# A change to a kernel

A Trainium2 kernel in Tile. Each change is traced through the code before it is run; then its result is given, and at the end why.

## The inputs

From the reference program:

~~~python
D_MODEL = 1024
BATCH = 1
SEQ = 512
DEPTH = 2
CHUNK = 64
D_CONV = D_MODEL // 4
CONV_WIDTH = 31
SB_HEAD_DIM = 64
D_SB = D_MODEL // 2
N_SB_HEADS = D_SB // SB_HEAD_DIM
RET_HEAD_DIM = 64
D_RET = D_MODEL // 4
N_RET_HEADS = D_RET // RET_HEAD_DIM
D_MIX = D_CONV + D_SB + D_RET
D_IN_PROJ = 2 * D_CONV + 3 * D_SB + 4 * D_RET
D_FF = ((8 * D_MODEL // 3 + 127) // 128) * 128
Q_BLOCK = 128
ROPE_BASE = 10000.0
EPS = 1e-6
DEPTH_2 = 1
MLA_WIDTH = D_MODEL // 2
MLA_V_DIM = 64
MLA_HEADS = MLA_WIDTH // MLA_V_DIM
MLA_QK_NOPE = 64
MLA_QK_ROPE = 32
MLA_Q_RANK = D_MODEL // 4
MLA_KV_RANK = D_MODEL // 8
ROPE_THETA = 10000.0
GDN_WIDTH = D_MODEL // 4
GDN_HEAD_DIM = 64
GDN_HEADS = GDN_WIDTH // GDN_HEAD_DIM
GDN_CONV = 4
POOL_WIDTH = D_MODEL - MLA_WIDTH - GDN_WIDTH
POOL_WINDOWS = (2, 4, 8, 16)
POOL_GROUPS = 4
POOL_GROUP_DIM = POOL_WIDTH // POOL_GROUPS
MIX_WIDTH = MLA_WIDTH + GDN_WIDTH + POOL_WIDTH
IN_PROJ_DIM = sum(IN_SIZES)
N_GROUPS = 4
EXPERTS_PER_GROUP = 8
def setup_inputs(seed=0):
    out = dict(first_inputs(seed))
    for name, value in second_inputs(seed + 1).items():
        if name != "x":
            out[name + "_2"] = value
    return out
def setup_inputs(seed=0):
    import zlib
    import numpy as np
    out = dict(_drawn_inputs(seed))
    spreads = {}
    factors = {'ffn1_norm': 2.707,
     'conv_ln_g': 4.112,
     'conv_ln_b': 4.161,
     'ret_norm_g': 4.755,
     'ffn2_norm': 3.888,
     'mla_q_norm_2': 8.0,
     'mla_kv_norm_2': 6.815,
     'gdn_out_norm_2': 17.42,
     'pool_scale_2': 9.701,
     'router_b_group_2': 26.716,
     'router_b_expert_2': 6.724}
    for name, (base, spread) in spreads.items():
        noise = np.random.default_rng([zlib.crc32(name.encode()), seed]).standard_normal(out[name].shape)
        drawn = base * np.exp(spread * noise) if base else spread * noise
        out[name] = __import__('jax').numpy.asarray(drawn.astype(out[name].dtype))
    for name, factor in factors.items():
        out[name] = (out[name] * factor).astype(out[name].dtype)
    return out
~~~

## The kernel

This version passes the check below. Parts that the changes do not touch are left out, as marked.

~~~python
import math
from contextlib import ExitStack
import numpy as np
import concourse.bass as bass
import concourse.tile as tile
from concourse import mybir
F32 = mybir.dt.float32
F32R = mybir.dt.float32r
I32 = mybir.dt.int32
BF16 = mybir.dt.bfloat16
AF = mybir.ActivationFunctionType
ALU = mybir.AluOpType
AX = mybir.AxisListType
PSUM = bass.MemoryType.PSUM
ALPHA = 2.0 ** 0.25
S, D, FF = 512, 1024, 2816
KT = D // 128
NJ = FF // 128
CHUNKS = [(0, 6), (6, 6), (12, 6), (18, 4)]
EPS, LN_EPS = 1e-6, 1e-5
NRAW, NRAW2 = 14, 1
W2RAW, T1BUFS, WBUFS = 2, 2, 5
ORDER = [(e + d, i) for e in range(33) for d, r in ((0, range(4)), (-1, range(4, 6))) if 0 <= e + d < 32 for i in r]
def pack_cols(w, cols):
    return np.ascontiguousarray(w[:, cols].reshape(-1, 128, len(cols)).transpose(1, 0, 2)).reshape(128, -1)
def prep(inp):
# ... lines 27 to 93 left out
    o["small2"] = np.ascontiguousarray(np.concatenate([
        gc, col(b["mla_q_norm"][0], 2), col(b["mla_kv_norm"][0], 1), col(b["pool_scale"][0], 2),
        col(np.tile(b["gdn_out_norm"][0], 2), 1), row(b["gdn_a_log"][0]), row(b["gdn_dt_bias"][0])], axis=1))
# ... lines 97 to 139 left out
    m, same = q, q // 64 == k // 64
# ... lines 141 to 153 left out
class Build:
    def __init__(self, ctx, tc, I, out, stop=None, start=None):
        self.start = start
        self.ctx, self.tc, self.nc, self.I, self.out, self.stop = ctx, tc, tc.nc, I, out, stop
        self.n, self.nload, self.raws = 0, 0, []
        ec = ctx.enter_context
        self.const = ec(tc.tile_pool(name="const", bufs=1))
        self.xp = ec(tc.tile_pool(name="xp", bufs=1))
    marks = []
    def mark(self, s):
        self.marks.append((self.n, s))
    def uid(self, s):
        self.n += 1
        return f"{s}_{self.n}"
    def wtile(self, src, width):
        nc = self.nc
        raw = self.wp.tile([128, 2048], F32, tag="raw", name=self.uid("raw"))
        hi = self.wp.tile([128, 2048], F32R, tag="whi", name=self.uid("whi"))
        lo = self.wp.tile([128, 2048], F32R, tag="wlo", name=self.uid("wlo"))
        nc.sync.dma_start(raw[:, :width], src)
        nc.scalar.activation(hi[:, :width], raw[:, :width], AF.Copy)
        nc.vector.tensor_tensor(lo[:, :width], raw[:, :width], hi[:, :width], op=ALU.subtract)
        return hi, lo
    def mm3(self, ps, wh, wl, xh, xl, start, stop):
        mm = self.nc.tensor.matmul
        mm(ps, wh, xh, start=start, stop=False)
        mm(ps, wh, xl, start=False, stop=False)
        mm(ps, wl, xh, start=False, stop=stop)
    def setup(self):
        nc, I = self.nc, self.I
        self.x = []
        for kt in range(KT):
            t = self.xp.tile([128, S], F32, tag="x", name=f"x{kt}", bufs=8)
            nc.sync.dma_start(t, I["xT"][:, kt * S:(kt + 1) * S])
            self.x.append(t)
        self.g = self.const.tile([128, 56], F32, name="norm_g")
        nc.sync.dma_start(self.g, I["norm_g"])
        self.ones = self.const.tile([128, 128], F32, name="ones")
        nc.vector.memset(self.ones, 1.0)
        c = self.const.tile([128, 256], F32, name="c128")
        nc.sync.dma_start(c, I["c128"][:, 0:256])
        self.ident, self.bones = c[:, 0:128], c[:, 128:256]
        self.sbmask_b, self.mmask_b, self.ident_b = (self.const.tile([128, 128], BF16, name=n) for n in ("sbmask", "mmask", "ident_b"))
        with self.tc.tile_pool(name="masks", bufs=1) as p:
# ... lines 198 to 201 left out
        self.mod = self.const.tile([128, 48], F32, name="mod")
        self.dram = self.ctx.enter_context(self.tc.tile_pool(name="dram", bufs=1, space=bass.MemoryType.DRAM))
        self.modd = self.dram.tile([48, 128], F32, name="modd")
        self.yd = self.dram.tile([48 * 64, D], F32, name="yd")
        self.bmod = self.const.tile([128, 48], F32, name="bmod")
        nc.sync.dma_start(self.bmod, I["b_mod"])
        self.eps = self.const.tile([128, 1], F32, name="eps")
        nc.vector.memset(self.eps, EPS)
    def setup2(self):
        nc, I = self.nc, self.I
        self.const2 = self.ctx.enter_context(self.tc.tile_pool(name="const2", bufs=1, reuse_waits="tile"))
        self.lneps = self.const2.tile([128, 1], F32, name="lneps")
        nc.vector.memset(self.lneps, LN_EPS)
        self.ones_b = self.const2.tile([128, 128], BF16, name="ones_b")
        nc.gpsimd.memset(self.ones_b, 1.0)
        self.tri_b = self.const2.tile([128, 128], BF16, name="tri_b")
        c = self.const2.tile([128, 255], F32, name="crt")
# ... lines 219 to 222 left out
        tile = lambda n, w, dt=F32: self.const2.tile([128, w], dt, name=n)
# ... lines 224 to 226 left out
    def rms_split(self, ni, fp):
# ... lines 228 to 230 left out
        for kt in range(KT):
            x, g = self.x[kt], self.g[:, ni * KT + kt:ni * KT + kt + 1]
            h = self.rp.tile([128, S], F32R, tag="xg", name=self.uid("xh"))
            lo = self.rp.tile([128, S], F32R, tag="xg", name=self.uid("xl"))
# ... lines 235 to 238 left out
            sq = fp.tile([128, S], F32, tag="t0", name=self.uid("sq"))
# ... lines 240 to 242 left out
            else:
                n = fp.tile([128, S], F32, tag="t1", name=self.uid("ssq"))
                nc.gpsimd.tensor_tensor(n, ssq, sq, op=ALU.add)
                ssq = n
        tot = self.ps.tile([128, S], F32, tag="o", name=self.uid("tot"), bufs=1)
        nc.tensor.matmul(tot, self.ones, ssq, start=True, stop=True)
        r = fp.tile([128, S], F32, tag="r", name=self.uid("r"), bufs=1)
        self.rsqrt(r, tot, 1.0 / D, self.eps, EPS, fp)
        return xh, xl, r
    def rsqrt(self, r, src, scale, eps_ap, eps, fp, tags=("t2", "t3"), tb=1):
        nc, shape = self.nc, list(r.shape)
        std = fp.tile(shape, F32, tag=tags[0], name=self.uid("std"), bufs=tb)
        nc.scalar.activation(std, src, AF.Sqrt, bias=eps_ap[:shape[0]], scale=scale)
        y = fp.tile(shape, F32, tag=tags[1], name=self.uid("y"), bufs=tb)
        nc.vector.tensor_scalar(y, src, scale, eps, op0=ALU.mult, op1=ALU.add)
        r0 = std
        nc.vector.reciprocal(r0, std)
        nc.vector.tensor_tensor(y, y, r0, op=ALU.mult)
        nc.vector.tensor_tensor(y, y, r0, op=ALU.mult)
        nc.vector.tensor_scalar(y, y, -0.5, 1.5, op0=ALU.mult, op1=ALU.add)
        nc.vector.tensor_tensor(r, r0, y, op=ALU.mult)
    def ffn(self, fi, ni):
        nc, tc, I = self.nc, self.tc, self.I
        with tc.tile_pool(name=self.uid("ffn"), bufs=2, reuse_waits="tile") as fp:
            xh, xl, r = self.rms_split(ni, fp)
            acts = {}
            def up(j):
                wh, wl = self.wtile(I["ffn_win"][fi, j], 2048)
                gp = self.ps.tile([128, S], F32, tag="mm", name=self.uid("gp"))
                up_ = self.ps.tile([128, S], F32, tag="mm", name=self.uid("up"))
# ... lines 273 to 276 left out
                gs = fp.tile([128, S], F32, tag="t0", name=self.uid("gs"))
                nc.vector.tensor_tensor(gs, gp, r, op=ALU.mult)
                s = fp.tile([128, S], F32, tag="t1", name=self.uid("s"))
                nc.scalar.activation(s, gs, AF.Silu)
                us = fp.tile([128, S], F32, tag="us", name=self.uid("us"))
                nc.vector.tensor_tensor(us, up_, r, op=ALU.mult)
                a = fp.tile([128, S], F32, tag="av", name=self.uid("a"))
                nc.vector.tensor_tensor(a, s, us, op=ALU.mult)
                acts[j] = self.split(a)
            def down(ci):
                j0, n = CHUNKS[ci]
                for mp in range(4):
                    src = I["ffn_wo6"][fi, ci * 4 + mp] if n == 6 else I["ffn_wo4"][fi, mp]
                    wh, wl = self.wtile(src, n * 256)
                    for q in range(2):
                        p = self.ps.tile([128, S], F32, tag="mm", name=self.uid("dp"))
                        for i in range(n):
                            c = slice(i * 256 + q * 128, i * 256 + q * 128 + 128)
                            ah, al = acts[j0 + i]
                            self.mm3(p, wh[:, c], wl[:, c], ah, al, i == 0, i == n - 1)
                        x = self.x[mp * 2 + q]
                        nc.vector.scalar_tensor_tensor(x, p, 0.5, x, op0=ALU.mult, op1=ALU.add)
# ... lines 299 to 307 left out
    def split(self, a):
        nc = self.nc
        h = self.rp.tile([128, S], F32R, tag="a", name=self.uid("ah"))
        lo = self.rp.tile([128, S], F32R, tag="a", name=self.uid("al"))
        nc.scalar.activation(h, a, AF.Copy)
        nc.vector.tensor_tensor(lo, a, h, op=ALU.subtract)
        return h, lo
    def load(self, pool, tag, shape, src, **kw):
        t = pool.tile(shape, F32, tag=tag, name=self.uid(tag), **kw)
        self.nc.sync.dma_start(t, src)
        return t
    def proj(self, src, xh, xl, order=range(KT)):
        wh, wl = self.wtile(src, 2048)
        out = [self.ps.tile([128, S], F32, tag="mm", name=self.uid("pj")) for _ in range(2)]
        for kt in range(KT):
            for q in range(2):
                c = slice(kt * 256 + q * 128, kt * 256 + q * 128 + 128)
                self.mm3(out[q], wh[:, c], wl[:, c], xh[kt], xl[kt], kt == 0, kt == KT - 1)
        return out
    def split_ps(self, p):
        nc = self.nc
        h = self.rp.tile([128, S], F32R, tag="a", name=self.uid("yh"))
        lo = self.rp.tile([128, S], F32R, tag="a", name=self.uid("yl"))
        nc.scalar.activation(h, p, AF.Copy)
        nc.vector.tensor_tensor(lo, p, h, op=ALU.subtract)
        return h, lo
    def mixer(self, l, ni):
        nc, tc, I, ps = self.nc, self.tc, self.I, self.ps
        mm, V, A, G = nc.tensor.matmul, nc.vector, nc.scalar, nc.gpsimd
        with tc.tile_pool(name=self.uid("mix"), bufs=2, reuse_waits="tile") as fp:
            def T(tag, shape=(128, S), dt=F32, **kw):
                return fp.tile(list(shape), dt, tag=tag, name=self.uid(tag), **kw)
# ... lines 340 to 342 left out
            rt = ps.tile([128, 4], F32, tag="o", name=self.uid("rt"), bufs=1)
# ... lines 344 to 348 left out
            def qk(i):
                pq, pk = self.proj(I["mix_win"][l, i], xh, xl)
                q, k = T("q"), T("k")
                V.scalar_tensor_tensor(q, pq, 0.125, r, op0=ALU.mult, op1=ALU.mult)
                V.tensor_tensor(k, pk, r, op=ALU.mult)
                return q, k
            def vproj():
                out = [ps.tile([128, S], F32, tag="mm", name=self.uid("pv")) for _ in range(4)]
# ... lines 357 to 369 left out
            def rvproj():
                wh, wl = self.wtile(I["mix_win"][l, 10], 2048)
                v = T("rv", (128, 4 * 256), bufs=1)
                for t in range(4):
                    ts = slice(t * 128, t * 128 + 128)
                    p = ps.tile([128, 256], F32, tag="mm", name=self.uid("prv"))
# ... lines 376 to 382 left out
            UNITS = [u for b in range(2) for u in ([(b, 3, 0)], [(b, 2, 0), (b, 0, 384)], [(b, 1, 0)])]
            def sb_weights(q, k):
                ws = {}
                for unit in UNITS:
                    z = ps.tile([128, S], F32, tag="z", name=self.uid("z"), bufs=2)
# ... lines 388 to 405 left out
            TUNITS = [[(0, 0, 0)], [(0, 1, 0), (0, 3, 384)], [(1, 0, 0)], [(1, 1, 0), (1, 3, 384)], [(0, 2, 0), (1, 2, 256)]]
            RUNITS = [u for b in range(2) for u in ([(b, 0, 0)], [(b, 1, 0), (b, 3, 384)], [(b, 2, 0)])]
            def sb_pair(i, q, k, v):
                ws = sb_weights(q, k)
                o = ps.tile([128, S], F32, tag="o", name=self.uid("sbo"), bufs=1)
                seen = {0: 0, 1: 0}
                for unit in TUNITS:
                    p = ps.tile([128, S], F32, tag="wt", name=self.uid("wtp"), bufs=1)
# ... lines 414 to 426 left out
            def conv(ci):
                pa, pb = self.proj(I["mix_win"][l, 6 + ci], xh, xl)
                bs, sg, vp = T("t0"), T("t1"), T("vp", (128, S + 30))
                V.tensor_tensor(bs, pb, r, op=ALU.mult)
                A.activation(sg, bs, AF.Sigmoid)
                V.tensor_tensor(sg, sg, r, op=ALU.mult)
                G.memset(vp[:, 0:30], 0.0)
                V.tensor_tensor(vp[:, 30:], pa, sg, op=ALU.mult)
                acc = T("acc")
                return vp, acc
            def taps(ci, vp, acc, k0, k1):
                for k in range(k0, k1):
                    w = cw[:, ci * 31 + k:ci * 31 + k + 1]
                    if k == 0:
                        V.tensor_scalar(acc, vp[:, 0:S], w, cb[:, ci:ci + 1], op0=ALU.mult, op1=ALU.add)
                    else:
                        V.scalar_tensor_tensor(acc, vp[:, k:k + S], w, acc, op0=ALU.mult, op1=ALU.add)
            def conv_norm(acc):
                mu = ps.tile([128, S], F32, tag="o", name=self.uid("mu"), bufs=1)
# ... lines 446 to 452 left out
                var = ps.tile([128, S], F32, tag="o", name=self.uid("var"), bufs=1)
# ... lines 454 to 464 left out
            def rot(p, cs, sn, tag):
                x, w = T("t0"), T("t1")
                V.tensor_tensor(x, p, r, op=ALU.mult)
                for b in range(4):
                    d, s = b * 32, (b ^ 1) * 32
                    V.tensor_copy(w[d:d + 32], x[s:s + 32])
                V.tensor_tensor(w, w, sn, op=ALU.mult)
                V.tensor_tensor(x, x, cs, op=ALU.mult)
                o = T(tag)
                V.tensor_tensor(o, x, w, op=ALU.add)
                return o
            def ret_qk(i, cs, sn):
                pq, pk = self.proj(I["mix_win"][l, 8 + i], xh, xl)
                return rot(pq, cs, sn, "q"), rot(pk, cs, sn, "k")
            def ret_pair(i, q, k, v):
                dec = [self.load(fp, "dec", [128, S], I["decay"][2 * i + b]) for b in range(2)]
                o = ps.tile([128, S], F32, tag="o", name=self.uid("ro"), bufs=1)
                seen = {0: 0, 1: 0}
                for unit in RUNITS:
                    z = ps.tile([128, S], F32, tag="z", name=self.uid("rz"), bufs=2)
# ... lines 485 to 494 left out
                mu = ps.tile([128, S], F32, tag="o", name=self.uid("rmu"), bufs=1)
# ... lines 496 to 499 left out
                var = ps.tile([128, S], F32, tag="o", name=self.uid("rvar"), bufs=1)
# ... lines 501 to 505 left out
            def gate():
                out = []
                for p in self.proj(I["mix_win"][l, 11], xh, xl):
                    g, sg = T("acc"), T("t0")
                    V.tensor_tensor(g, p, r, op=ALU.mult)
                    A.activation(sg, g, AF.Sigmoid)
                    V.tensor_tensor(g, g, sg, op=ALU.mult)
                    out.append(g)
                return out
# ... lines 515 to 543 left out
            for mp in range(4):
                wh, wl = self.wtile(I["mix_wout"][l, mp], 2048)
                for q in range(2):
                    p = ps.tile([128, S], F32, tag="mm", name=self.uid("op"))
# ... lines 548 to 552 left out
    def mod_step(self, fp, i):
        nc = self.nc
        if i < 8:
            if i == 0:
                self.zero = fp.tile([128, D], F32, tag="zero", name="zero", bufs=1)
                nc.gpsimd.memset(self.zero, 0.0)
            nc.sync.dma_start(self.yd[2048 + i * 128:2048 + i * 128 + 128, :], self.zero)
        if i % 24 == 0:
            c = fp.tile([128, D], F32, tag="wm", name=self.uid("craw"), bufs=2)
            nc.sync.dma_start(c, self.I["c"].broadcast_to([128, D]))
            self.cact = fp.tile([128, D], F32, tag="cact", name=self.uid("cact"), bufs=1)
# ... lines 564 to 567 left out
    def mod_end(self):
        V = self.nc.vector
        V.tensor_tensor(self.mod, self.mod, self.bmod, op=ALU.add)
        for sec in (1, 2, 4, 5):
            m = self.mod[:, sec * 8:sec * 8 + 8]
            V.tensor_scalar(m, m, 1.0, None, op0=ALU.add)
        p = self.ps.tile([48, 128], F32, tag="wt", name="modT", bufs=1)
        self.nc.tensor.transpose(p, self.mod, self.ident)
        row = self.rp.tile([128, S], F32, tag="a", name="modrow")
        V.tensor_copy(row[0:48, 0:128], p)
        self.nc.sync.dma_start(self.modd, row[0:48, 0:128])
    def wsplit(self, src, hi, lo):
        raw = self.w2.tile([128, S], F32, tag="raw", name=self.uid("raw2"), bufs=W2RAW)
        self.nc.sync.dma_start(raw, src)
        self.nc.scalar.activation(hi, raw, AF.Copy)
        self.nc.vector.tensor_tensor(lo, raw, hi.bitcast(F32), op=ALU.subtract)
    def wtile2(self, src, width=1024):
        hi, lo = (self.w2.tile([128, 1024], F32R, tag=t, name=self.uid(t + "2")) for t in ("whi", "wlo"))
        for c in range(0, width, S):
            self.wsplit(src[:, c:c + S], hi[:, c:c + S], lo[:, c:c + S])
        return hi, lo
    def ytile(self, dt=F32R):
        return self.yp.tile([128, S], dt, tag="y", name=self.uid("y2"), bufs=28)
    def split2(self, src, scale=None, to=None):
        nc = self.nc
        h, lo = to or (self.ytile(), self.ytile())
        if scale is None:
            nc.scalar.activation(h, src, AF.Copy)
            nc.vector.tensor_tensor(lo, src, h.bitcast(F32), op=ALU.subtract)
        else:
            nc.scalar.activation(h, src, AF.Copy, scale=scale)
            nc.vector.scalar_tensor_tensor(lo, src, scale, h.bitcast(F32), op0=ALU.mult, op1=ALU.subtract)
        return h, lo
    def second(self):
        nc, tc, I = self.nc, self.tc, self.I
        mm, V, A, G = nc.tensor.matmul, nc.vector, nc.scalar, nc.gpsimd
        ec = self.ctx.enter_context
        TP = lambda name, **kw: tc.tile_pool(name=name, bufs=2, reuse_waits="tile", **kw)
# ... lines 606 to 608 left out
        ps = self.st2.enter_context(tc.tile_pool(name="ps2", bufs=1, space=PSUM, reuse_waits="tile"))
        ds = ExitStack()
        dp = ds.enter_context(TP("gdn"))
        def P(tag, shape=(128, S)):
            return ps.tile(list(shape), F32, tag=tag, name=self.uid("p" + tag), bufs=2)
        def T(tag, shape=(128, S), dt=F32, pool=dp, **kw):
            return pool.tile(list(shape), dt, tag=tag, name=self.uid(tag), **kw)
# ... lines 616 to 628 left out
        y = [None] * 8
        def token_rsqrt(ssq, scale, pool=dp):
            p, r4 = P("z", (128, 4)), T("r4", (128, 4))
            for t in range(4):
                mm(p[:, t:t + 1], ssq[:, t * 128:t * 128 + 128], self.ones[:, 0:1], start=True, stop=True)
            self.rsqrt(r4, p, scale, self.eps, EPS, pool, tags=("s8a", "s8b"), tb=2)
            b = P("z")
            for t in range(4):
                mm(b[:, t * 128:t * 128 + 128], r4[:, t:t + 1].to_broadcast([128, 128]), self.ident, start=True, stop=True)
            return r4, b
# ... lines 639 to 648 left out
        _, rb = token_rsqrt(ssq, 1.0 / D)
# ... lines 650 to 666 left out
        def proj(i):
            wh, wl = self.wtile2(I["win2"][i])
            p = P("mm")
            for kt in range(KT):
                c = slice(kt * 128, kt * 128 + 128)
                self.mm3(p, wh[:, c], wl[:, c], hh[kt], hl[kt], kt == 0, kt == KT - 1)
            return p
# ... lines 674 to 677 left out
        def cols4(t, i):
            v = t.rearrange("p (t i b) -> p t i b", t=4, i=2)[:, :, i, :]
            return v[:, :, :, None].to_broadcast([128, 4, 2, 64])
# ... lines 681 to 737 left out
            def feat(src, tag):
                pt = P("g")
                for t in range(4):
                    nc.tensor.transpose(pt[:, t * 128:t * 128 + 128], src[:, t * 128:t * 128 + 128], self.ident)
                d = T(tag)
                A.activation(d, pt, AF.Copy)
                return d
# ... lines 745 to 825 left out
        GT = lambda tag, shape=(128, S), **kw: T(tag, shape, pool=gp, **kw)
        state = [None]
        Q, AL, U, W, oh = {}, {}, {}, {}, {}
        def gdn_scores(t):
# ... lines 830 to 835 left out
            QK, AT = GT("QK"), GT("Y")
# ... lines 837 to 855 left out
        def gdn_level(t, l):
# ... lines 857 to 860 left out
            Y = GT("Y")
# ... lines 862 to 875 left out
        def gdn_solve(t):
            QK, H = Q[t], t // 2
# ... lines 878 to 880 left out
            UW = GT("UW")
# ... lines 882 to 891 left out
            MB = []
            for c in range(2):
# ... lines 894 to 899 left out
                M, B = GT("M", (64, 256)), GT("B", (64, 256))
# ... lines 901 to 907 left out
            for c in range(2):
                M, B = MB[c]
# ... lines 910 to 920 left out
            for n, (b, i) in enumerate(bi):
                rows = slice(64 * b, 64 * b + 64)
                mm(po[rows, hs(i)], u(n), QK[:, hs(n)], start=i == 0, stop=False, skip_group_check=True)
                for c in range(2):
                    if old[c] is not None:
                        mm(po[rows, i * 128 + c * 64:i * 128 + c * 64 + 64], old[c][:, h6(n)],
                           qp[:, n * 128 + c * 64:n * 128 + c * 64 + 64], start=False, stop=False, skip_group_check=True)
            for i in range(2):
                if t % 2 == 0:
                    oh[H, i] = GT("o", (128, 256))
                A.activation(oh[H, i][:, t % 2 * 128:t % 2 * 128 + 128], po[:, hs(i)], AF.Copy)
        def gdn_out(H):
            p = P("g", (128, 8))
            for i in range(2):
                sq = T("t0")[:, 0:256]
                A.activation(sq, oh[H, i], AF.Square)
                for j in range(2):
                    c = (i * 2 + j) * 2
                    mm(p[:, c:c + 2], sq[:, j * 128:j * 128 + 128], self.bones[:, 0:128:64], start=True, stop=True)
            rs = T("r8", (128, 8))
            self.rsqrt(rs, p, 1.0, self.eps, EPS, dp, tags=("s8a", "s8b"), tb=2)
            p = P("g")
            for c in range(4):
                for b in range(2):
                    mm(p[64 * b:64 * b + 64, c * 128:c * 128 + 128], rs[:, c * 2 + b:c * 2 + b + 1].to_broadcast([128, 64]),
                       self.ident, start=True, stop=True)
            hs2 = slice(H * 256, H * 256 + 256)
# ... lines 948 to 959 left out
        def gdn(H):
            t0 = 2 * H
            self.mark('scores')
            gdn_scores(t0)
            gdn_scores(t0 + 1)
            self.mark('levels')
            for l in range(1, 6):
                gdn_level(t0, l)
                gdn_level(t0 + 1, l)
            self.mark('solve')
            gdn_solve(t0)
            gdn_solve(t0 + 1)
# ... lines 972 to 988 left out
        wk = [fp.tile([128, S], F32R, tag=t, name=self.uid(t), bufs=1) for t in ("wkh", "wkl")]
        self.wsplit(I["w_ukv"][0], *wk)
        vt = []
        for t in range(4):
            p = P("mm")
            ts = slice(t * 128, t * 128 + 128)
            mm(p, ckv[0][:, ts], wv[0][:, 0:S], start=True, stop=False)
            mm(p, ckv[1][:, ts], wv[0][:, 0:S], start=False, stop=False)
            mm(p, ckv[0][:, ts], wv[1][:, 0:S], start=False, stop=True)
            v = self.ytile(F32)
            A.activation(v, p, AF.Copy, scale=rkvt[:, t:t + 1])
            vt.append(v)
        wq = [None]
        QU = {0: [[(0, 0), (1, 128)]], 1: [[(2, 0)], [(3, 0)]]}
        KU = {0: [[(0, 0), (1, 256)]], 1: [[(0, 0), (1, 256)], [(2, 0), (3, 256)]]}
        def mla_pair(hp, H):
            ws = {}
            nk, hs2 = 256 * (H + 1), slice(H * 256, H * 256 + 256)
            for b in range(2):
# ... lines 1008 to 1020 left out
                for unit in QU[H]:
                    z = P("z")
                    w = T("w", pool=fp, bufs=WBUFS)
                    for qb, c0 in unit:
                        n, q0 = (qb + 1) * 128, qb % 2 * 128
                        mm(z[:, c0:c0 + n], q[:, q0:q0 + 128], k[:, 0:n], start=True, stop=False)
                        mm(z[:, c0 + n - 128:c0 + n], self.ident_b, self.mmask_b, start=False, stop=True)
                    for qb, c0 in unit:
                        n, s1 = (qb + 1) * 128, slice(qb, qb + 1)
                        V.tensor_reduce(mx[:, s1], z[:, c0:c0 + n], axis=AX.X, op=ALU.max, negate=True)
                        A.activation(w[:, c0:c0 + n], z[:, c0:c0 + n], AF.Exp, bias=mx[:, s1], accum_out=sm_[:, s1])
                        V.reciprocal(ri[:, s1], sm_[:, s1])
                        V.tensor_scalar(w[:, c0:c0 + n], w[:, c0:c0 + n], ri[:, s1], None, op0=ALU.mult)
# ... lines 1034 to 1053 left out
        NT = lambda tag, shape=(128, 256), dt=F32, **kw: T(tag, shape, dt, pool=h2p, **kw)
        sums = {}
        def out_proj(H, between=None):
            hs2 = slice(H * 256, H * 256 + 256)
            s, st = None, self.ytile(F32)
            for m in range(8):
                wh, wl = self.wtile2(I["wout2"][m])
                if between:
                    self.loads(2 if m < 7 else NRAW - 14 + 8)
                    if m == 2:
                        between()
                p = P("mm", (128, 256))
                for n, kt in enumerate((6, 7, 0, 1, 2, 4, 5, 3)):
                    c = slice(kt * 128, kt * 128 + 128)
                    self.mm3(p, wh[:, c], wl[:, c], *(t[:, hs2] for t in y[kt]), n == 0, n == 7)
                x = self.x[m][:, hs2]
                V.scalar_tensor_tensor(x, p, self.mod[:, 16 + m:17 + m], x, op0=ALU.mult, op1=ALU.add)
                if 0 < m < 7:
                    n = st[:, m % 2 * 256:m % 2 * 256 + 256]
                    G.tensor_tensor(n, s, x, op=ALU.add)
                    s = n
# ... lines 1075 to 1078 left out
        def router_consts():
            V.tensor_tensor(col(g2b2, 0), col(gb, 0), col(self.mod, 4), op=ALU.mult)
            V.tensor_tensor(col(g2b2, 1), col(gb, 1), col(self.mod, 4), op=ALU.mult)
            V.tensor_tensor(col(g2b2, 1), col(g2b2, 1), col(self.mod, 3), op=ALU.add)
            p = P("z", (128, 36))
            for m in range(8):
                mm(p, g2b2[:, 8 + m:9 + m].to_broadcast([128, 128]), wr[:, m * 36:m * 36 + 36], start=m == 0, stop=m == 7)
            V.tensor_tensor(c2b, c2b, p, op=ALU.add)
            for m in range(8):
                V.tensor_scalar(wr[:, m * 36:m * 36 + 36], wr[:, m * 36:m * 36 + 36], g2b2[:, m:m + 1], None, op0=ALU.mult)
        def layer_norm1(H):
            hs2 = slice(H * 256, H * 256 + 256)
            mu, var, L = P("wt", (128, 256)), P("z", (128, 256)), P("z", (36, 256))
            mm(mu, self.ones, sums[H], start=True, stop=False)
            mm(mu, self.ones, self.x[7][:, hs2], start=False, stop=True)
            for m in range(8):
                x = self.x[m][:, hs2]
# ... lines 1096 to 1106 left out
            for j in range(2):
                nc.tensor.transpose(pt[:, j * 96:j * 96 + 96], lt[:, j * 128:j * 128 + 128], self.ident[0:96, 0:96])
            rs, lg = NT("rs", (128, 2), bufs=1), NT("lg", (128, 72), bufs=1)
            self.rsqrt(rs, pt[:, 64:192:96], 1.0 / D, self.lneps, LN_EPS, h2p, tags=("bsa", "bsb"))
            for j in range(2):
                V.scalar_tensor_tensor(lg[:, j * 36:j * 36 + 36], pt[:, j * 96:j * 96 + 36], rs[:, j:j + 1], c2b, op0=ALU.mult, op1=ALU.add)
            rb = P("z", (128, 256))
            for j in range(2):
                mm(rb[:, j * 128:j * 128 + 128], rs[:, j:j + 1].to_broadcast([128, 128]), self.ident, start=True, stop=True)
            self.route(H, lg, NT, P)
            for m in range(8):
                x = self.x[m][:, hs2]
                V.tensor_tensor(x, x, rb, op=ALU.mult)
        def h2_parts(H):
            hs2 = slice(H * 256, H * 256 + 256)
            for half in range(2):
                h = []
                for m in range(half * 4, half * 4 + 4):
                    h.append(T("h2", (128, 256), pool=h2p, bufs=8))
                    A.activation(h[-1], self.x[m][:, hs2], AF.Identity, scale=g2b2[:, m:m + 1], bias=g2b2[:, 8 + m:9 + m])
                for j in range(2):
                    pt = P("g")
                    for q in range(4):
                        nc.tensor.transpose(pt[:, q * 128:q * 128 + 128], h[q][:, j * 128:j * 128 + 128], self.ident)
                    hh, hl = (t[2 * H + j][:, half * 512:half * 512 + 512] for t in (self.hh, self.hl))
                    A.activation(hh, pt, AF.Copy)
                    V.tensor_tensor(hl, pt, hh.bitcast(F32), op=ALU.subtract)
# ... lines 1134 to 1154 left out
        hp = ec(tc.tile_pool(name="h2", bufs=4, reuse_waits="tile"))
        self.hh = [hp.tile([128, D], F32R, tag="hh", name=f"hh{t}") for t in range(4)]
        self.hl = [hp.tile([128, D], F32R, tag="hl", name=f"hl{t}") for t in range(4)]
        self.rawp = ec(tc.tile_pool(name="raw", bufs=NRAW, reuse_waits="tile"))
# ... lines 1159 to 1164 left out
        def between():
            self.mark('ln0')
            router_consts()
            layer_norm1(0)
            self.mark('out1')
# ... lines 1170 to 1177 left out
    def route(self, H, lg, T, P):
        nc = self.nc
        mm, V, A = nc.tensor.matmul, nc.vector, nc.scalar
        N = lambda n, dt=F32: T(f"rt{n}", (128, 2 * n), dt, bufs={1: 8, 4: 3, 8: 6, 32: 1}[n])
        v = lambda t, n: t.rearrange("p (t c) -> p t c", t=2)
        up = lambda t, n: t[:, :, None].to_broadcast([128, 2, n])
        def first_max(x3, n):
            m, d, eq, mv = N(1), N(n), N(n), N(1)
            V.reduce_max(m, x3, axis=AX.X)
            V.tensor_tensor(v(d, n), x3, up(m, n), op=ALU.subtract)
            V.scalar_tensor_tensor(v(eq, n), v(d, n), 0.0, self.down[:, None, 8 - n:8].to_broadcast([128, 2, n]),
                                   op0=ALU.is_ge, op1=ALU.mult)
            V.reduce_max(mv, v(eq, n), axis=AX.X)
            V.tensor_tensor(v(eq, n), v(eq, n), up(mv, n), op=ALU.is_equal)
            return d, eq
        def total(t, n):
            s = N(1)
            V.reduce_sum(s, v(t, n), axis=AX.X)
            return s
# ... lines 1197 to 1205 left out
        _, o2 = first_max(v(d2, 8), 8)
        hs = slice(H * 64, H * 64 + 64)
        for k, o in enumerate((o1, o2)):
            V.tensor_tensor(self.OH[k][:, hs].rearrange("p (t g e) -> p t g e", t=2, g=4), og4,
                            v(o, 8)[:, :, None, :].to_broadcast([128, 2, 4, 8]), op=ALU.mult)
        V.tensor_tensor(self.ohs[:, hs], self.OH[0][:, hs], self.OH[1][:, hs], op=ALU.add)
        rank = P("wt", (128, 64))
        for t in range(2):
            for s in range(2 * H + t + 1):
                mm(rank[:, t * 32:t * 32 + 32], self.ones_b if s < 2 * H + t else self.tri_b, self.ohs[:, s * 32:s * 32 + 32],
                   start=s == 0, stop=s == 2 * H + t)
        V.tensor_tensor(self.sk[:, hs], rank, self.ohs[:, hs], op=ALU.mult)
# ... lines 1218 to 1223 left out
        V.reciprocal(se, se)
        V.tensor_tensor(v(ex, 8), v(ex, 8), up(se, 8), op=ALU.mult)
        pk = []
        for o in (o1, o2):
# ... lines 1228 to 1230 left out
        V.tensor_tensor(den, pk[0], pk[1], op=ALU.add)
        V.reciprocal(den, den)
        V.tensor_tensor(den, den, gp, op=ALU.mult)
        for k in range(2):
            V.tensor_tensor(self.wgt.rearrange("p (t k) -> p t k", k=2)[:, 2 * H:2 * H + 2, k], pk[k], den, op=ALU.mult)
    def addresses(self, T, P):
        nc = self.nc
        mm, V = nc.tensor.matmul, nc.vector
        B = lambda n, w, dt=F32: T("ad_" + n, (128, w), dt, bufs=1)
        cnt = P("aT", (128, 32))
        for t in range(4):
            mm(cnt, self.ones_b, self.ohs[:, t * 32:t * 32 + 32], start=t == 0, stop=t == 3)
# ... lines 1243 to 1245 left out
        V.tensor_tensor(f, c[:, :, None].to_broadcast([128, 32, 7]), self.over[:, None, :].to_broadcast([128, 32, 7]), op=ALU.is_gt)
        nb, incl, ds = B("nb", 32), B("incl", 32), B("dsel", 32)
        V.reduce_sum(nb, f, axis=AX.X)
        V.tensor_tensor_scan(incl, self.ones[:, 0:32], nb, 0.0, op0=ALU.mult, op1=ALU.add)
        V.tensor_copy(self.ovn, incl[:, 31:32])
        V.tensor_tensor(ds, incl, nb, op=ALU.subtract)
        V.tensor_tensor(ds, ds, self.iota32, op=ALU.subtract)
        V.tensor_scalar(ds, ds, 31.0, None, op0=ALU.add)
        f = big.rearrange("p (i e) -> p i e", e=32)
        up = lambda v: v[:, None, :].to_broadcast([128, 16, 32])
        V.tensor_tensor(f, up(incl), self.iota16[:, :, None].to_broadcast([128, 16, 32]), op=ALU.is_le)
        ov = B("ov", 16)
        V.reduce_sum(ov, f, axis=AX.X)
        V.tensor_scalar(ov, ov, 31.0, None, op0=ALU.min)
        V.tensor_copy(self.ove, ov)
        V.tensor_tensor(f, f, up(nb), op=ALU.mult)
        V.reduce_sum(ov, f, axis=AX.X)
        V.tensor_tensor(ov, self.iota16, ov, op=ALU.subtract)
        V.tensor_scalar(self.ovs, ov, 64.0, 64.0, op0=ALU.mult, op1=ALU.add)
        re = {}
        for n, src in (("r", self.r1), ("e", self.iota32), ("d", ds)):
            re[n] = B("re" + n, 8)
            for k in range(2):
                m = big[:, k * 128:k * 128 + 128].rearrange("p (t e) -> p t e", t=4)
                s = src.rearrange("p (t e) -> p t e", t=4) if n == "r" else src[:, None, :].to_broadcast([128, 4, 32])
                V.tensor_tensor(m, self.OH[k].rearrange("p (t e) -> p t e", t=4), s, op=ALU.mult)
                V.reduce_sum(re[n].rearrange("p (t k) -> p t k", k=2)[:, :, k], m, axis=AX.X)
# ... lines 1273 to 1275 left out
        V.tensor_scalar(rb, ri, 6, None, op0=ALU.logical_shift_right)
        V.tensor_scalar(rl, ri, 63, None, op0=ALU.bitwise_and)
# ... lines 1278 to 1283 left out
        V.scalar_tensor_tensor(lf, rf, 64.0, lf, op0=ALU.mult, op1=ALU.add)
        V.tensor_copy(self.addr, lf)
    def loads(self, n):
        for _ in range(n):
            i = self.nload
            self.nload += 1
            if i < len(ORDER):
                k, src = i % (NRAW + 14 + NRAW2), self.I["w_moe"][ORDER[i]]
                if NRAW <= k < NRAW + 14:
                    raw = [self.ytile(F32) for _ in range(2)]
                    for c in range(2):
                        self.nc.sync.dma_start(raw[c], src[:, c * S:c * S + S])
                else:
                    pool, bufs = (self.rawp, NRAW) if k < NRAW else (self.ep, NRAW2)
                    t = pool.tile([128, 1024], F32, tag="raw", name=self.uid("raw"), bufs=bufs)
                    self.nc.sync.dma_start(t, src)
                    raw = [t[:, 0:S], t[:, S:1024]]
                self.raws.append(raw)
    def moe(self):
        self.mark('moe')
        nc, tc, I = self.nc, self.tc, self.I
        mm, V, A, G = nc.tensor.matmul, nc.vector, nc.scalar, nc.gpsimd
        ps = self.ctx.enter_context(tc.tile_pool(name="ps3", bufs=1, space=PSUM, reuse_waits="tile"))
        ep = self.ep = self.ctx.enter_context(tc.tile_pool(name="moe", bufs=2, reuse_waits="tile"))
        def P(tag, shape=(128, S)):
            return ps.tile(list(shape), F32, tag=tag, name=self.uid("p" + tag), bufs=2)
        def T(tag, shape, dt=F32, **kw):
            return ep.tile(list(shape), dt, tag=tag, name=self.uid(tag), **kw)
# ... lines 1312 to 1315 left out
        def weights(i):
            return self.raws.pop(0)
        def onehot(sk, n):
            oh = T(f"onehot{n}", (128, 4 * n * 64), F32R, bufs=1)
            o4 = oh.rearrange("p (t e s) -> p t e s", t=4, e=n)
            for t in range(4):
                V.tensor_tensor(o4[:, t], self.iota64[:, None, :].to_broadcast([128, n, 64]),
                                sk(t)[:, :, None].to_broadcast([128, n, 64]), op=ALU.is_equal)
            return oh
        def gather(oh, n, kp):
            w = n * 64
            p = P("x", (128, 2 * w))
            for q in range(2):
                for t in range(4):
                    for h in (self.hh, self.hl):
                        kt = kp * 2 + q
                        mm(p[:, q * w:(q + 1) * w], h[t][:, kt * 128:kt * 128 + 128], oh[:, t * w:(t + 1) * w],
                           start=t == 0 and h is self.hh, stop=t == 3 and h is self.hl)
            x = T(f"x{n}", (128, 2 * w), bufs=8 if n == 4 else 4)
            A.activation(x, p, AF.Copy)
            return x
        def up(weights, x, n, e):
            p = P("up", (128, 256))
            for i in range(4):
                w = weights(i)
# ... lines 1341 to 1349 left out
        def down(weights, a, dst, queues=(G, G)):
            pt = P("aT", (128, 128))
            nc.tensor.transpose(pt, a, self.ident)
            at = T("aT", (128, 128))
            A.activation(at, pt, AF.Copy)
            p = P("y")
            for q in range(2):
                w = weights(4 + q)
                for c in range(2):
                    mm(p[64 * c:64 * c + 64], at[:, q * 64:q * 64 + 64], w[c], start=q == 0, stop=q == 1)
            yv = T("yv", (128, S))
            V.tensor_tensor(yv, p, gt2, op=ALU.mult)
            for c in range(2):
                queues[c].dma_start(dst[:, c * 512:c * 512 + 512], yv[64 * c:64 * c + 64])
        raw = lambda name: self.rawp.tile([128, D], F32, tag="raw", name=self.uid(name), bufs=NRAW)
        x = oh = prev = None
        for e in range(32):
            b, i = divmod(e, 4)
            sk = lambda b: lambda t: self.sk[:, t * 32 + b * 4:t * 32 + b * 4 + 4]
            if e == 0:
                oh = onehot(sk(0), 4)
                x = [gather(oh, 4, kp) for kp in range(4)]
            if i == 0 and b < 7:
                oh = onehot(sk(b + 1), 4)
            if e == 1:
                self.addresses(T, P)
            if i == 2 and b < 7:
                nx = [gather(oh, 4, kp) for kp in range(2)]
            if i == 3 and b < 7:
                nx += [gather(oh, 4, kp) for kp in range(2, 4)]
            if e == 31:
                gl, bl = raw("lnrow"), raw("lnrow")
                for r, t in enumerate((gl, bl)):
                    nc.sync.dma_start(t, I["ln_rows"][r:r + 1].broadcast_to([128, D]))
                xt = [raw("xt") for _ in range(4)]
                aI, dw = T("aI", (128, 128), bufs=1), T("onehot4", (128, 8 * 128), bufs=1)
                V.tensor_scalar(aI, self.ident, ALPHA, None, op0=ALU.mult)
                for c in range(8):
                    V.tensor_scalar(dw[:, c * 128:c * 128 + 128], self.ident, self.wgt[:, c:c + 1], None, op0=ALU.mult)
            a = up(weights, x, 4, i)
            self.loads(4)
            if i == 3 and b < 7:
                x = nx
            if prev:
                down(*prev)
                self.loads(2)
            prev = weights, a, self.yd[e * 64:e * 64 + 64]
        down(*prev, queues=(G, nc.sync))
        for t in range(4):
            for half in range(2):
                p = P("x")
                for q in range(4):
                    mm(p[:, q * 128:q * 128 + 128], self.x[half * 4 + q][:, t * 128:t * 128 + 128], aI, start=True, stop=True)
                A.activation(xt[t][:, half * S:half * S + S], p, AF.Copy)
        self.further(T, onehot, gather, up, down)
        yk = []
        for c in range(8):
            yk.append(raw("yk"))
            G.indirect_dma_start(out=yk[c], out_offset=None, in_=self.yd,
                                 in_offset=bass.IndirectOffsetOnAxis(ap=self.addr[:, c:c + 1], axis=0))
        for t in range(4):
            p = [P(("x", "up", "aT", "y")[t]) for _ in range(2)]
            for half in range(2):
                c = slice(half * S, half * S + S)
                for k in range(2):
                    mm(p[half], dw[:, (t * 2 + k) * 128:(t * 2 + k) * 128 + 128], yk[t * 2 + k][:, c], start=k == 0, stop=k == 1)
            st, mv, o = T("bst", (128, 2, 6)), T("bmv", (128, 2)), xt[t]
            for half in range(2):
                c = slice(half * S, half * S + S)
                V.tensor_tensor(o[:, c], p[half], o[:, c], op=ALU.add)
                V.bn_stats(st[:, half], o[:, c])
            V.bn_aggr(mv, st)
            rs, nb = T("brs", (128, 1)), T("bnb", (128, 1))
            self.rsqrt(rs, mv[:, 1:2], 1.0, self.lneps, LN_EPS, ep, tags=("bsa", "bsb"), tb=2)
            V.scalar_tensor_tensor(nb, mv[:, 0:1], -1.0, rs, op0=ALU.mult, op1=ALU.mult)
            A.activation(o, o, AF.Identity, scale=rs, bias=nb)
            V.tensor_tensor(o, o, gl, op=ALU.mult)
            for half, E in enumerate((V, G)):
                c = slice(half * S, half * S + S)
                E.tensor_tensor(o[:, c], o[:, c], bl[:, c], op=ALU.add)
                nc.sync.dma_start(self.out[0, t * 128:t * 128 + 128, c], o[:, c])
    def further(self, T, onehot, gather, up, down):
        nc, I = self.nc, self.I
        n = nc.values_load(self.ovn[0:1, 0:1], min_val=0, max_val=15)
        with self.tc.For_i(0, n, 1) as i:
            e = nc.values_load(self.ove[0:1, bass.ds(i, 1)], min_val=0, max_val=31)
            def weights(j):
                raw = self.rawp.tile([128, 1024], F32, tag="raw", name=self.uid("raw"), bufs=NRAW)
                nc.sync.dma_start(raw, I["w_moe"][bass.ds(e, 1), j].rearrange("o p c -> p (o c)"))
                return raw[:, 0:S], raw[:, S:1024]
            sh = T("sh", (128, 4))
            nc.vector.tensor_scalar(sh, self.sk.rearrange("p (t e) -> p t e", t=4)[:, :, bass.ds(e, 1)].rearrange("p t o -> p (t o)"),
                                    self.ovs[:, bass.ds(i, 1)], None, op0=ALU.subtract)
            oh = onehot(lambda t: sh[:, t:t + 1], 1)
            x = [gather(oh, 1, kp) for kp in range(4)]
            down(weights, up(weights, x, 1, 0), self.yd.rearrange("(b s) d -> b s d", s=64)[bass.ds(i + 32, 1)].rearrange("o s d -> s (o d)"))
    def dump_x(self):
        for kt in range(KT):
            self.nc.sync.dma_start(self.I["dbg"][:, kt * S:(kt + 1) * S], self.x[kt])
    def run(self):
# ... lines 1450 to 1452 left out
        if self.start:
            with self.tc.tile_pool(name="modp", bufs=2) as fp:
                for m in range(48):
                    self.mod_step(fp, m)
        self.wp = first.enter_context(self.tc.tile_pool(name="wp", bufs=2))
        self.rp = first.enter_context(self.tc.tile_pool(name="rp", bufs=16))
        self.ps = first.enter_context(self.tc.tile_pool(name="ps", bufs=4, space=PSUM))
        for l in range(0 if self.start else 2):
            for i, f in enumerate((lambda: self.ffn(2 * l, 3 * l), lambda: self.mixer(l, 3 * l + 1),
                                   lambda: self.ffn(2 * l + 1, 3 * l + 2))):
                f()
# ... lines 1464 to 1470 left out
        if self.stop == "y2":
            with self.tc.tile_pool(name="dbg", bufs=2) as dp:
                for kt in range(8):
                    t = dp.tile([128, S], F32, name=f"dbg{kt}", tag="dbg")
# ... lines 1475 to 1482 left out
def build(tc, I, out, stop=None, start=None):
    with ExitStack() as ctx:
        Build(ctx, tc, I, out, stop, start).run()
def kernel(**inputs):
    import concourse.bacc as bacc
    from concourse.bass_utils import run_bass_kernel_spmd
    arrays = {f"in_{n}_dram": v for n, v in prep(inputs).items()}
    nc = bacc.Bacc("TRN2", target_bir_lowering=False, num_devices=1)
    I = {n[3:-5]: nc.dram_tensor(n, v.shape, mybir.dt.from_np(v.dtype), kind="ExternalInput").ap()
         for n, v in arrays.items()}
    out = nc.dram_tensor("out_0_dram", (1, S, D), F32, kind="ExternalOutput").ap()
    with tile.TileContext(nc) as tc:
        build(tc, I, out)
    r = run_bass_kernel_spmd(nc, [arrays], core_ids=[0])
    return r.results[0]["out_0_dram"]
~~~

## The check

Each version is built for the chip and then run in the instruction-level simulator with its race detector on. The run must end, and the outputs must be finite and agree with the reference within bounds. A version can fail by a data race, a semaphore race, a deadlock, NaN or inf, wrong values, a read of memory that it has not written, or a refusal by the build. The simulator fills memory that was never written with NaN and refuses most reads of bytes that still belong to an earlier tile. Tile gives a tile its slot at its first write; tiles of one tag take their slots in the order in which the code first writes them, while other ready work may be reordered; a deadlock over slots is found when the kernel is built.

## Change 1, to the kernel above

~~~diff
--- before.py
+++ after.py
@@ -1381,7 +1381,6 @@
                 gl, bl = raw("lnrow"), raw("lnrow")
                 for r, t in enumerate((gl, bl)):
                     nc.sync.dma_start(t, I["ln_rows"][r:r + 1].broadcast_to([128, D]))
-                xt = [raw("xt") for _ in range(4)]
                 aI, dw = T("aI", (128, 128), bufs=1), T("onehot4", (128, 8 * 128), bufs=1)
                 V.tensor_scalar(aI, self.ident, ALPHA, None, op0=ALU.mult)
                 for c in range(8):
@@ -1395,38 +1394,37 @@
                 self.loads(2)
             prev = weights, a, self.yd[e * 64:e * 64 + 64]
         down(*prev, queues=(G, nc.sync))
-        for t in range(4):
+        def residual(t):
+            p = [P(("x", "up", "aT", "y")[t % 2 * 2 + half]) for half in range(2)]
             for half in range(2):
-                p = P("x")
                 for q in range(4):
-                    mm(p[:, q * 128:q * 128 + 128], self.x[half * 4 + q][:, t * 128:t * 128 + 128], aI, start=True, stop=True)
-                A.activation(xt[t][:, half * S:half * S + S], p, AF.Copy)
+                    mm(p[half][:, q * 128:q * 128 + 128], self.x[half * 4 + q][:, t * 128:t * 128 + 128], aI, start=q == 0, stop=False,
+                       skip_group_check=True)
+            return p
         self.further(T, onehot, gather, up, down)
         yk = []
         for c in range(8):
             yk.append(raw("yk"))
             G.indirect_dma_start(out=yk[c], out_offset=None, in_=self.yd,
                                  in_offset=bass.IndirectOffsetOnAxis(ap=self.addr[:, c:c + 1], axis=0))
+        acc = [residual(t) for t in range(4)]
         for t in range(4):
-            p = [P(("x", "up", "aT", "y")[t]) for _ in range(2)]
+            st, mv, o, p = T("bst", (128, 2, 6)), T("bmv", (128, 2)), raw("o"), acc[t]
             for half in range(2):
                 c = slice(half * S, half * S + S)
                 for k in range(2):
-                    mm(p[half], dw[:, (t * 2 + k) * 128:(t * 2 + k) * 128 + 128], yk[t * 2 + k][:, c], start=k == 0, stop=k == 1)
-            st, mv, o = T("bst", (128, 2, 6)), T("bmv", (128, 2)), xt[t]
-            for half in range(2):
-                c = slice(half * S, half * S + S)
-                V.tensor_tensor(o[:, c], p[half], o[:, c], op=ALU.add)
-                V.bn_stats(st[:, half], o[:, c])
+                    mm(p[half], dw[:, (t * 2 + k) * 128:(t * 2 + k) * 128 + 128], yk[t * 2 + k][:, c], start=False, stop=k == 1,
+                       skip_group_check=True)
+                V.bn_stats(st[:, half], p[half])
             V.bn_aggr(mv, st)
             rs, nb = T("brs", (128, 1)), T("bnb", (128, 1))
             self.rsqrt(rs, mv[:, 1:2], 1.0, self.lneps, LN_EPS, ep, tags=("bsa", "bsb"), tb=2)
             V.scalar_tensor_tensor(nb, mv[:, 0:1], -1.0, rs, op0=ALU.mult, op1=ALU.mult)
-            A.activation(o, o, AF.Identity, scale=rs, bias=nb)
-            V.tensor_tensor(o, o, gl, op=ALU.mult)
-            for half, E in enumerate((V, G)):
+            for half in range(2):
                 c = slice(half * S, half * S + S)
-                E.tensor_tensor(o[:, c], o[:, c], bl[:, c], op=ALU.add)
+                A.activation(o[:, c], p[half], AF.Identity, scale=rs, bias=nb)
+                V.tensor_tensor(o[:, c], o[:, c], gl[:, c], op=ALU.mult)
+                (V if half and t > 1 else G).tensor_tensor(o[:, c], o[:, c], bl[:, c], op=ALU.add)
                 nc.sync.dma_start(self.out[0, t * 128:t * 128 + 128, c], o[:, c])
     def further(self, T, onehot, gather, up, down):
         nc, I = self.nc, self.I
~~~

### Trace

1. The diff, hunk by hunk.
 - Hunk 1 removes `xt = [raw("xt") for _ in range(4)]`: four tiles of tag `raw` in `rawp` (NRAW = 14 slots).
 - Hunk 2a replaces the residual loop with `residual(t)`. It takes two PSUM tiles per t from tags x/up or aT/y and writes them in four column blocks, with `start=q == 0, stop=False, skip_group_check=True`. The ScalarE evacuation into `xt` is gone.
 - Hunk 2b moves the residual matmuls from before `self.further` to after the indirect gathers, as `acc = [residual(t) for t in range(4)]`.
 - Hunk 2c makes the `dw` matmuls accumulate on the same banks (`start=False, stop=k == 1`). `bn_stats` then reads PSUM, and the SBUF addition disappears.
 - Hunk 2d allocates `raw("o")`. Per half, ScalarE normalises from PSUM into `o`, VectorE multiplies by `gl`, and G or V adds `bl`.

2. PSUM slots. The pool `ps3` is used through `P`, which passes `bufs=2`; the printed tags are x, up, aT and y, so 4 × 2 = 8 banks.
 - Does holding all eight accumulators at once exceed that? t=0 takes index 0+half: x, up. t=1 takes 2+half: aT, y. t=2 takes x, up again, and t=3 takes aT, y again.
 - Each tag is taken exactly twice, and nothing after the loop calls `P`: `self.rsqrt` takes its temporaries from `ep`, as `fp.tile`.
 - A `(128, 128)` aT tile in `down` shares its tag with a full `(128, 512)` one, and slots are sized to the largest, 2 KiB, one bank.

3. Can the eight first writes wait for ever?
 - The earlier users of the tags are `gather`, `up`, `down` and the body of `further`.
 - `gather` reads its p by `A.activation(x, p, AF.Copy)`, and `down` reads by `A.activation(at, pt, AF.Copy)` and `V.tensor_tensor(yv, p, gt2, op=ALU.mult)`. Part of `up` is left out, but it is not changed.
 - These readers depend on nothing in `acc`. The residual matmuls need only `self.x` and `aI`, so all eight can be written before any `yk` lands. The `dw` matmuls wait for the gathers, and the gathers wait for `yd`, `self.addr` and free raw slots. There is no cycle through PSUM.

4. Raw slots. Live at the tail are `gl`, `bl`, eight `yk` and four `o`: 2 + 8 + 4 = 14 = NRAW.
 - Old count: `gl`, `bl`, four `xt`, eight `yk` = 14, the same total with a later first write for the last four.
 - Inside `further`, `weights(j)` takes raw tiles while `gl` and `bl` hold two slots; up to twelve can be free, where previously eight could be.
 - The tail order is yk[0..7], then o[0], o[1], o[2], o[3]. Does o[0] need the release of a yk? No, since the fourteenth tile still fits. No slot needs a release that depends on itself. SBUF does not grow, since the tag and its size are unchanged.

5. The written-bits, by hand for t=0, half=0.
 - q=0: `self.x[0][:, 0:128]` by `aI` into columns 0:128, start=True. The Trainium skill's PSUM page says the first matmul clears the bits of the whole bank on the quadrants written; 128 output partitions cover all four. The bits of columns 0:128 are then set.
 - q=1, columns 128:256, start=False: the bits are clear, so the data overwrite and set. q=2 and q=3 do likewise, up to column 512.
 - k=0: `dw[:, 0:128]` by `yk[0][:, 0:512]`, start=False: every bit is set, so it adds. k=1 adds `dw[:, 128:256]` by yk[1] and stops.
 - Last trip, t=3, half=1: `self.x[4..7][:, 384:512]`, then dw blocks 6 and 7 with yk[6], yk[7] columns 512:1024. The indices match the old code's.

6. Could q=1 be issued before q=0, so that the later clear makes the first `dw` matmul overwrite columns 128:256?
 - The four write disjoint columns, so byte overlap alone would not bind them. The bank tracking gives two TensorE instructions on one bank of a tensor queue order, and the tile gets its slot with its first write, the q=0 matmul in code order.
 - TensorE matmuls start and complete in program order, as the skill states; only weight loads are pulled ahead.
 - The kernel also uses this shape in `gdn_solve`: `start=i == 0, stop=False, skip_group_check=True` over `hs(i)`, and it needs the same order. The `dw` matmuls overlap every block, so they follow all four. The suspicion closes on queue order.

7. Operands. `self.x`, `aI`, `dw` and `yk` are all F32, so each matmul has matching types and output in F32 PSUM with N = 128 or 512.
 - `V.bn_stats(st[:, half], p[half])` has one PSUM input of 512 fp32; VectorE may read PSUM.
 - `A.activation(o[:, c], p[half], AF.Identity, scale=rs, bias=nb)` reads PSUM and writes SBUF with [128, 1] operands, legal for ScalarE.
 - `(V if half and t > 1 else G).tensor_tensor` gives GpSimd only `o` and `bl`, both SBUF; no PSUM operand reaches it.

8. Bank conflicts. Who touches p[half] of one t? PE writes it, V's `bn_stats` reads it, then A reads it.
 - V waits for the k=1 matmul by data. A needs `rs` and `nb`, which need `bn_aggr(mv, st)`, which needs both `bn_stats`. So A's read comes after V's reads of both banks.
 - While A reads t's banks, PE and V may work on t+1, whose four-tag pattern gives different banks: t=0 x/up slot one, t=1 aT/y, t=2 the other x/up slots.

9. First writers. `o[:, c]` is written whole by ScalarE before the multiply, the addition and the DMA of that half. `aI` and `dw` are written at e == 31 before the loop; `aI` now lives across `further`, as `dw` already did, under its own tag with `bufs=1`, which `further` does not request in its printed lines.
 - `self.x` is allocated in `xp`, held for the whole kernel; nothing printed after the old place writes it.
 - The waits lost with the removed block are only those of the xt copies and of the SBUF addition.

10. Values. Old: o = ALPHA·x + (w0·y0 + w1·y1). New: the same three terms in one fp32 accumulator. Mean and variance come from the same sum, and rs·v + nb, times gl, plus bl is unchanged. Only rounding order moves.

11. Weighing. No fault is met. The riskiest new access is the `dw` matmul with `start=False` on a bank whose bits were cleared by one 128-column matmul. `start=q == 0` issued first on the bank, with TensorE's program order, closes it. Slot counts of 8 banks and 14 raw tiles are exact but sufficient. The forecast is that the version will pass.

Verdict before the run: it passes the check (chance of passing: 90 in 100).

### Result

The version passed the check.

## Why change 1 passed

A near version deadlocked:

~~~text
DeadlockException: Deadlock detected!
Tile px_3671_19311 (needed by I-19278, BassTileLoopBlock from kernel.py::1433) is waiting for a slot of tag 'x' of pool 'ps3' (bufs=2); only 1 of that tag's slots is held (by px_3665_19244), but this control-flow block can't start until as many are free as its body uses.
If the tiles on a line above must be live at the same time, raise bufs= for their tag or give some of them another tag.
  line 1493, in kernel: with tile.TileContext(nc) as tc:
~~~

From that version to this one:

~~~diff
--- before.py
+++ after.py
@@ -1402,5 +1402,4 @@
                        skip_group_check=True)
             return p
-        acc = [residual(0), residual(1)]
         self.further(T, onehot, gather, up, down)
         yk = []
@@ -1409,5 +1408,5 @@
             G.indirect_dma_start(out=yk[c], out_offset=None, in_=self.yd,
                                  in_offset=bass.IndirectOffsetOnAxis(ap=self.addr[:, c:c + 1], axis=0))
-        acc += [residual(2), residual(3)]
+        acc = [residual(t) for t in range(4)]
         for t in range(4):
             st, mv, o, p = T("bst", (128, 2, 6)), T("bmv", (128, 2)), raw("o"), acc[t]
~~~

The tightest place is the PSUM pool `ps3`. `acc = [residual(t) for t in range(4)]` holds two tiles each of tags x, up, aT and y, every slot that `bufs=2` gives. They stay held until `bn_stats` and the ScalarE normalisation have read them, which needs `yk`, gathered after `self.further`.

The near version called `residual(0), residual(1)` before `self.further`. Its message gives the rule: the loop block "can't start until as many are free as its body uses". It waits for a slot of tag `x`, with one held by `px_3665_19244`, likely the x tile of `residual(0)`. The body's `gather` calls `P("x", ...)` four times, enough to use both slots. That tile is released only after `dw` matmuls that read `yk`, gathered from `self.yd`, which the loop also writes through `down`. So loop and tile wait on each other.

Here all four `residual` calls follow `self.further`, so no accumulator is held across the loop. In the kernel before the change the residual stood before the loop too, but `A.activation(xt[t]..., p, AF.Copy)` emptied each bank at once.

The sums survive because `start=q == 0` is first on its bank and TensorE matmuls complete in program order, as the skill states.

The trace in hindsight. The forecast was right. Step 3's list of earlier users of the tags is incomplete: it leaves out `addresses`, called at `e == 1`, which takes `P("aT", (128, 32))`; the change does not touch it, and the conclusion stands. Step 3 bore most on the real risk: it saw that the readers in `further` "depend on nothing in `acc`", and step 1 noted the move "to after the indirect gathers". Neither named the rule that a loop block needs its body's slots free before it starts, so step 3 closed the cycle without showing why no accumulator of tag `x` may be held across `self.further`. Recounted: 8 banks, and 2 + 8 + 4 = 14 raw tiles. Step 3 admitted that part of `up` is left out. The pass settles the slot counts and the accumulated values in the simulator; the order in step 6 on a chip is not run and rests on the skill.

To carry over. When an accumulator's evacuation is deferred past a runtime loop, check whether its PSUM tile is first written before the loop and whether the loop's body uses that tag, because the message shows that the block waits for all the slots its body uses.
